# A change to a kernel

A Trainium2 kernel in raw Bass. Each change is traced through the code before it is run; then its result is given, and at the end why.

## The inputs

From the reference program:

~~~python
D_MODEL = 1024
BATCH = 1
SEQ = 512
DEPTH = 2
N_MIXERS = 2
N_A = (DEPTH + 1) // 2
N_B = DEPTH // 2
EPS = 1e-6
M_HEADS = 8
M_DV = D_MODEL // M_HEADS
M_DK = M_DV // 2
M_CHUNK = 128
GATE_CAP = 15.0
A_IN = 2 * M_HEADS * M_DK + 2 * D_MODEL + 2 * M_HEADS
G_CHUNK = 128
G_FFN = 4 * D_MODEL
G_HALF = G_FFN // 2
G_GROUP = 128
G_GROUPS = G_HALF // G_GROUP
FFN_HIDDEN = 4 * D_MODEL
DEPTH_2 = 1
Q_BLOCK = 128
H_A = 8
QK_NOPE = 128
QK_ROPE = 64
V_DIM = 128
Q_LORA = 256
KV_LORA = 128
ROPE_THETA = 10000.0
H_B = 16
KV_B = 4
GROUP = H_B // KV_B
HD_B = 64
WINDOW = 128
NUM_BUCKETS = 32
MAX_DISTANCE = 128
D_FF = 2816
CONV_W = 3
W_IN_SIZES = (Q_LORA, KV_LORA + QK_ROPE, H_B * HD_B, KV_B * HD_B, KV_B * HD_B, D_MODEL, D_MODEL)
W_IN_COLS = sum(W_IN_SIZES)
W_IN_SPLITS = tuple(int(s) for s in np.cumsum(W_IN_SIZES)[:-1])
_drawn_inputs = setup_inputs
def setup_inputs(seed=0):
    out = dict(first_inputs(seed))
    for name, value in second_inputs(seed + 1).items():
        if name != "x":
            out[name + "_2"] = value
    return out
def setup_inputs(seed=0):
    import zlib
    import numpy as np
    out = dict(_drawn_inputs(seed))
    spreads = {}
    factors = {'b_b_in': 7.853,
     'b_ln_g': 3.307,
     'b_ln_b': 8.0,
     'norm1_g_2': 5.248,
     'q_a_norm_g_2': 8.0,
     'kv_a_norm_g_2': 8.0,
     'sinks_2': 8.0,
     'conv_b_2': 19.99,
     'norm2_g_2': 7.882}
    for name, (base, spread) in spreads.items():
        noise = np.random.default_rng([zlib.crc32(name.encode()), seed]).standard_normal(out[name].shape)
        drawn = base * np.exp(spread * noise) if base else spread * noise
        out[name] = __import__('jax').numpy.asarray(drawn.astype(out[name].dtype))
    for name, factor in factors.items():
        out[name] = (out[name] * factor).astype(out[name].dtype)
    return out
~~~

## The kernel

This version passes the check below. Parts that the changes do not touch are left out, as marked.

~~~python
import math
from contextlib import ExitStack
import numpy as np
import concourse.bass as bass
from concourse import mybir
F32 = mybir.dt.float32
F32R = mybir.dt.float32r
I32 = mybir.dt.int32
ALU = mybir.AluOpType
ACT = mybir.ActivationFunctionType
AX = mybir.AxisListType.X
P = 128
S = 512
D = 1024
KB = D // P
NC = S // P
EPS = 1e-6
HID = 4 * D
# ... lines 19 to 21 left out
A_IN = 2 * HEADS * DK + 2 * D + 2 * HEADS
NSGU = 2 * D // P
QL, KVL, ROPE = 256, 128, 64
WH, WKV, WD, SPAN = 16, 4, 64, 384
W_IN2 = QL + KVL + ROPE + WH * WD + 2 * WKV * WD + 2 * D
DFF = 2816
FB = DFF // P
TILE = 2048
NEG = -1.0e30
ROWS = [[("ada_b", 96), ("b_b_in", 32)],
# ... lines 32 to 49 left out
NORMS = [("x0", 8), ("q_lat", 2), ("kv_lat", 1), ("fin", 1)]
NI = {name: i for i, (name, _) in enumerate(NORMS)}
# ... lines 52 to 59 left out
ADA_HEAD = 8
# ... lines 61 to 66 left out
def program(nc, A, out):
    ctx = ExitStack()
    with ctx:
# ... lines 70 to 89 left out
        def sem(name):
            if name not in sems:
                sems[name] = ctx.enter_context(nc.semaphore(name))
            return sems[name]
# ... lines 94 to 99 left out
        raw = [at(f"raw{i}", "RAW", [P, TILE], F32, i * 8192) for i in range(2)]
        w_hi = [at(f"w_hi{i}", "WHI", [P, TILE], F32R, i * 8192) for i in range(2)]
        w_lo = [at(f"w_lo{i}", "WLO", [P, TILE], F32R, i * 8192) for i in range(2)]
# ... lines 103 to 105 left out
        diag = at("diag", "S2", [P, S], F32, 2048)
        rs_sb = at("rs_sb", "C", [P, S])
        x_tok = at("x_tok", "Y", [P, NC, D])
        ada_head = [at(f"ada_head{i}", "GU"[i // 4], [P, KB, 256], F32, (i % 4) * 8192) for i in range(8)]
# ... lines 110 to 115 left out
        ones = sm("ones", [P, P])
        V = sm("vcols", [P, NCOL])
        mods = sm("mods", [P, 96])
        c_act = sm("c_act", [P, KB])
# ... lines 120 to 122 left out
        acc = sm("ada_acc", [P, 2, 256])
# ... lines 124 to 126 left out
        bank = [ctx.enter_context(nc.psum_tensor(f"bank{i}", [P, S], F32)) for i in range(8)]
        RS = bank[6]
        stat = bank[7][:, 0:NC]
        def col(name, i=0, n=1):
            return V[:, COL[name] + i:COL[name] + i + n]
# ... lines 132 to 141 left out
        v_tok = at("v_tok", "G", [P, NC, D], F32, 16384)
# ... lines 143 to 171 left out
        v_all = at("v_all", "G", [P, NC, 2 * D])
        u_T = at("u_T", "U", [P, NSGU, S])
        bin_bc = at("bin_bc", "Y", [P, 2 * D])
        lng_bc = at("lng_bc", "Y", [P, 2 * D], F32, 8192)
        lnb_bc = at("lnb_bc", "AD", [P, 2 * D])
# ... lines 177 to 196 left out
        vl = at("v_lat", "Y", [P, NC, D])
# ... lines 198 to 212 left out
        x_out = at("x_out", "Y", [P, NC, D])
# ... lines 214 to 220 left out
        def r3(slot, kc=KB):
            return raw[slot][:, 0:kc * 256].rearrange("p (k n) -> p k n", k=kc)
# ... lines 223 to 227 left out
        def f32(ap):
            return ap.bitcast(F32)
        @block.sync
        def _(sp):
            sp.dma_start(cst[:], A["cst"]).then_inc(sem("cst_in"), 16)
            for i, rows in enumerate(ROWS):
                r = 0
                for name, n in rows:
                    names = "abcd"[:len(A[name].shape)]
                    src = A[name].rearrange(" ".join(names) + " -> (" + " ".join(names) + ")")
                    src = src.rearrange("(r p) -> r p", p=P)
                    r0 = P if (name, n) == ("conv_w_2", 4) else 0
                    sp.dma_start(rows_sb[i][r:r + n, :], src[r0:r0 + n, :]).then_inc(sem("rows_in"), 16)
                    r += n
            xt = A["x"].rearrange("a (c p) d -> p (a c) d", p=P)
            for c in range(NC):
                sp.dma_start(x_tok[:, c, :], xt[:, c, :]).then_inc(sem("x_in"), 16)
            for a in range(ADA_HEAD):
                sp.dma_start(ada_head[a][:], cols(A["ada_w"][0], a * 256, 256)).then_inc(sem(f"ada_head{a // 2}"), 16)
            def tile_in(slot, dst, src, t):
                if t is not None:
                    sp.wait_ge(sem("split_done"), t - 1)
                sp.dma_start(dst, src).then_inc(sem(f"tile_in{slot}"), 16)
            w = A["a_w_in"][0]
            for s in range(2):
                tile_in(s, r3(s), cols(w, s * 256, 256), None)
            def a_in(i):
                for s in range(2):
                    tile_in(s, r3(s), cols(w, (2 * i + s + 2) * 256, 256), 2 * i + s + 2)
            sp.wait_ge(sem("ada_summed"), ADA_HEAD)
            sp.wait_ge(sem("gw_zero"), 1)
            for i in range(2):
                sp.dma_start(gw_raw[:, :, 32 * i:32 * i + 8], cols(w, A_IN - 16 + 8 * i, 8)).then_inc(sem("gates_in"), 16)
                sp.dma_start(b_gates[:, i:i + 1], A["a_b_if"][:, 8 * i:8 * i + 8].rearrange("o h -> h o"))\
                  .then_inc(sem("gates_in"), 16)
            loop(sp, 5, a_in)
            def n_tiles(w, t0, n, c0=0):
                def body(i):
                    for s in range(2):
                        tile_in(s, r3(s), cols(w, (2 * i + s) * 256 + c0, 256), t0 + 2 * i + s)
                loop(sp, n // 2, body)
            def ffn(i, t0):
                w1, w2 = A["ffn_w1"][i], A["ffn_w2"][i].rearrange("(g r) n -> r g n", r=D)
                def group(g):
                    for j in range(4):
                        tile_in(j % 2, r3(j % 2), cols(w1, g * 1024 + j * 256, 256), t0 + 8 * g + j)
                    rows = w2[:, bass.ds(g, 1), :].rearrange("r g n -> r (g n)")
                    for j in range(4):
                        tile_in(j % 2, r3(j % 2), cols(rows, j * 256, 256), t0 + 8 * g + 4 + j)
                loop(sp, 4, group)
            n_tiles(A["a_w_out"][0], T0["a_out"], 4)
            sp.wait_ge(sem("mix_out"), 8)
            sp.dma_start(relb[:], A["rel_bias_2"]).then_inc(sem("t5_in"), 16)
            sp.dma_start(onehot[:], A["onehot"]).then_inc(sem("t5_in"), 16)
            sp.dma_start(bandm[:], A["bandm"]).then_inc(sem("t5_in"), 16)
            ffn(0, T0["ffn0"])
            n_tiles(A["b_w_in"][0], T0["b_in"], 2, 2 * D)
            sp.wait_ge(sem("h_ready1"), 8 * BOUNDS["ffn0"] + 1)
            sp.dma_start(bin_bc[:], row_bc(A["b_b_in"][:, 2 * D:4 * D])).then_inc(sem("bin_in"), 16)
            n_tiles(A["b_w_in"][0], T0["b_in"] + 2, 6, 2 * D + 512)
# ... lines 288 to 296 left out
            w2 = A["b_w_out"][0].rearrange("(g r) n -> r g n", r=D)
# ... lines 298 to 310 left out
            for i in range(2):
                src = cols(A["w_q_b_2"][0], i * 768, 768)
                tile_in(i, raw[i][:, 0:1536].rearrange("p (k n) -> p k n", k=2), src, t0 + i)
            for i in range(2):
                tile_in(i, raw[i][:, 0:1024], A["w_kv_b_2"][0][:, i * 1024:i * 1024 + 1024], t0 + 2 + i)
# ... lines 316 to 330 left out
            for b0, nb in CONV:
# ... lines 332 to 336 left out
                for j in range(4):
                    src = down[:, b0:b0 + nb, j * 256:j * 256 + 256]
                    tile_in(j % 2, r3(j % 2, nb), src, t0 + j)
# ... lines 340 to 345 left out
        def _(pe):
            def evacuated(bk, q):
                pe.wait_ge(sem(f"evac{bk}"), q + 1)
            def tile(t, s, q, hi, lo, kc=KB, tok=False, ready=None):
                pe.wait_ge(sem("split_done"), t + 1)
                wh = w_hi[s][:, 0:kc * 256].rearrange("p (k n) -> p k n", k=kc)
                wl = w_lo[s][:, 0:kc * 256].rearrange("p (k n) -> p k n", k=kc)
                for b in range(2):
                    evacuated(2 * s + b, q)
                    for half in range(2 if tok else 1):
                        for k in range(kc):
                            if b == 0 and half == 0:
                                for which, n in ready or []:
                                    pe.wait_ge(which, n + k + 1)
                            if tok:
                                c = 2 * b + half
                                ab = [(hi[:, k, c * P:c * P + P], wh[:, k]), (hi[:, k, c * P:c * P + P], wl[:, k]),
                                      (lo[:, k, c * P:c * P + P], wh[:, k])]
                                o = bank[2 * s + b][:, half * 256:half * 256 + 256]
                            else:
                                bs = slice(b * P, b * P + P)
                                ab = [(wh[:, k, bs], hi[:, k]), (wh[:, k, bs], lo[:, k]), (wl[:, k, bs], hi[:, k])]
                                o = bank[2 * s + b][:]
                            for j, (x, y) in enumerate(ab):
                                mm = pe.matmul(o, x, y, start=(k == 0 and j == 0), stop=(k == kc - 1 and j == 2))
                    mm.then_inc(sem("block_done"), 1)
            def ada_mm(a, s):
                pe.wait_ge(sem("ada_summed"), a + 1)
                for j in range(2):
# ... lines 375 to 380 stand in the diff
                        continue
                    pe.wait_ge(sem("sq_ready"), SQ0[name] + b + 1)
                    for c in range(NC):
                        mm = pe.matmul(stat[:, c:c + 1], sq[:, c * P:c * P + P], ones[:, 0:1],
                                       start=(b == 0 and c == 0), stop=(b == len(blocks) - 1 and c == NC - 1),
                                       skip_group_check=True)
                    mm.then_inc(sem("sq_used"), 1)
            def spread(name, out=None, dg=None):
                pe.wait_ge(sem("diag_ready"), NI[name] + 1)
                pe.matmul(RS[:] if out is None else out, ones[:], (diag if dg is None else dg)[:],
                          start=True, stop=True).then_inc(sem("rs_ready"), 1)
            def sums(half, n, sq, first=True, last=True):
                pe.wait_ge(sem(f"sq_ready{half}"), n + 1)
                for c in range(2):
                    mm = pe.matmul(bank[4 * half][:, c:c + 1], sq[:, half * HALF + c * P:half * HALF + c * P + P],
                                   ones[:, 0:1], start=(first and c == 0), stop=(last and c == 1), skip_group_check=True)
                mm.then_inc(sem(f"sq_used{half}"), 1)
            def x_sums(name, half, blocks=range(KB)):
                for b in blocks:
                    sums(half, 9 * BOUNDS[name] + 1 + b, T[b % 2], b == 0, b == KB - 1)
            def spread_half(half, n):
                pe.wait_ge(sem(f"diag_ready{half}"), n + 1)
                pe.matmul(bank[4 * half][:, 0:HALF], ones[:], diag[:, half * HALF:half * HALF + HALF],
                          start=True, stop=True).then_inc(sem(f"rs_ready{half}"), 1)
            def pair(t, q, hi, lo, ready=None, between=None):
                for half in range(2):
                    hs = slice(half * HALF, half * HALF + HALF)
                    for m in range(4):
                        s, b = m // 2, m % 2
                        if half == 0:
                            pe.wait_ge(sem("split_done"), t + s + 1)
                            evacuated(m, q)
                        wh, wl = (w[s][:, 0:KB * 256].rearrange("p (k n) -> p k n", k=KB) for w in (w_hi, w_lo))
# ... lines 414 to 449 left out
            def gate_step(t):
# ... lines 451 to 474 left out
                if t == 10:
                    pe.wait_ge(sem("gate_funcs"), 3)
                    pe.wait_ge(sem("nm_copied"), 8)
                    for a, src in enumerate([s8, lf8, em8]):
                        for c in range(NC):
                            o = 64 + (a * NC + c) * 8
                            pe.transpose(bank[7][:, o:o + 8], src[:, c * P:c * P + P], ident[0:8, 0:8])
# ... lines 482 to 486 left out
            def mixer():
# ... lines 488 to 510 left out
                def numerator(c):
# ... lines 512 to 515 left out
                    for hg in range(2):
                        pe.wait_ge(sem("m_p"), 2 * c + hg + 1)
                        for j in range(4):
# ... lines 519 to 521 left out
                            mm = pe.matmul(bank[7][:, 216 + h:217 + h], T[hg][:, j * P:j * P + P], ones[:, 0:1],
                                           start=True, stop=True)
                        mm.then_inc(sem("m_num"), 1)
                def to_state(c):
# ... lines 526 to 529 left out
                    for pair in range(4):
# ... lines 531 to 533 left out
                        mm = pe.matmul(bank[7][:, 224 + pair:225 + pair], k_p, ones[:, 0:1], start=True, stop=True)
# ... lines 535 to 544 left out
                to_state(0)
                numerator(0)
                for c in range(NC):
                    if c + 1 < NC:
                        scores(c + 1)
                        from_state(c + 1)
                    if c + 1 < NC - 1:
                        to_state(c + 1)
                    turn_hh(c)
                    if c + 1 < NC:
                        numerator(c + 1)
            pe.wait_ge(sem("cst_in"), 16)
            pe.wait_ge(sem("rows_in"), 16 * sum(len(r) for r in ROWS))
            c0 = 0
            for i, rows in enumerate(ROWS):
                n = sum(k for _, k in rows)
                mm = pe.transpose(bank[4][:, c0:c0 + n], rows_sb[i][0:n, :], ident[0:n, 0:n])
                c0 += n
            mm.then_inc(sem("cols_ready"), 1)
            pe.wait_ge(sem("ones_set"), 1)
            pe.wait_ge(sem("x_in"), 16 * NC)
            for b in range(KB):
                if b >= 4:
                    pe.wait_ge(sem("x_copied"), b - 3)
                for c in range(NC):
                    mm = pe.transpose(bank[b % 4][:, c * P:c * P + P], x_tok[:, c, b * P:b * P + P], ident)
# ... lines 571 to 580 stand in the diff
                    ada_mm(ADA_HEAD + 2 * i + s, s)
                    gate_step(2 * i + s)
            mixer()
            t0, q0 = T0["a_out"], N0["a_out"] // 4
            pe.wait_ge(sem("mix_out"), 2 * NC)
            for i in range(2):
                tile(t0 + i, i % 2, q0 + i // 2, h_hi, h_lo, ready=None)
                ada_mm(20 + i, i % 2)
            pe.wait_ge(sem("t5_in"), 48)
            pe.matmul(bank[6][0:WH, :], relb[:], onehot[:], start=True, stop=True).then_inc(sem("t5_mm"), 1)
            def last_ada():
                for i in range(2, 4):
                    ada_mm(20 + i, i % 2)
                pe.wait_ge(sem("ada_added"), 1)
            boundary("a_out", t0 + 2, q0 + 1, h_hi, h_lo, before_second=last_ada)
            def ffn(name, first, ada):
                t0, q0 = T0[name], N0[name] // 4
                def group(g, ada=ada, last=False, after=None):
                    if after:
                        pair(t0, q0, h_hi, h_lo, after, second_norm(after))
                    for j in range(2 if after else 0, 6 if last else 8):
                        up = j < 4
                        ready = None
                        if j == 4:
                            ready = [(sem("ffn_g"), G0[name] + 4 + 8 * g)]
                        tile(t0 + 8 * g + j, j % 2, q0 + 4 * g + j // 2, h_hi if up else g_hi, h_lo if up else g_lo,
                             ready=ready)
                        if ada and (not last or j < 2):
                            ada_mm(22 + 8 * g + j, j % 2)
# ... lines 610 to 617 left out
            for half in range(2):
                for s in range(2):
                    m = 2 * s + half
                    if half == 0:
                        pe.wait_ge(sem("split_done"), t0 + s + 1)
                    evacuated(m, q0)
                    wh, wl = (w[s][:].rearrange("p (k n) -> p k n", k=KB) for w in (w_hi, w_lo))
# ... lines 625 to 675 left out
            for c in range(NC):
                mm = pe.matmul(bank[4][:, c:c + 1], T[2][:, c * P:c * P + P], ones[:, 0:1], start=(c == 0),
# ... lines 678 to 682 left out
            def low(s, t, jobs, ready):
                nonlocal n
                pe.wait_ge(sem("split_done"), t + 1)
# ... lines 686 to 694 left out
            for i in range(2):
                wh, wl = (w[i][:, 0:1536].rearrange("p (k n) -> p k n", k=2) for w in (w_hi, w_lo))
# ... lines 697 to 699 left out
            for i in range(2):
                wh, wl = (w[i][:, 0:1024].rearrange("p (h d) -> p h d", h=4) for w in (w_hi, w_lo))
# ... lines 702 to 810 left out
        def _(act):
            def done(s, b, q):
                act.wait_ge(sem("block_done"), 4 * q + 2 * s + b + 1)
            def w_split(u, s, n):
                act.wait_ge(sem(f"tile_in{s}"), 16 * (u + 2))
                act.wait_ge(sem("block_done"), n)
                act.activation(w_hi[s][:], raw[s][:], ACT.Copy).then_inc(sem("hi_done"), 1)
            def step_end(u, s, q):
                w_split(u, s, 4 * q + 2 * s + 2)
            def ada_in(a, layer, piece):
                act.wait_ge(sem("ada_summed"), a)
                act.dma_start(ada_raw[:], cols(A["ada_w"][layer], piece * 256, 256)).then_inc(sem("ada_in"), 16)
            def h_split(shift):
                for b in range(KB):
                    act.wait_ge(sem("hs_ready"), b + 1)
                    act.activation(h_hi[:, b], T[b % 4][:], ACT.Identity, bias=mods[:, shift + b:shift + b + 1])\
# ... lines 827 to 835 left out
            def boundary(name, u, q, y, shift):
# ... lines 837 to 839 left out
                def rs_out(half, n):
                    act.wait_ge(sem(f"rs_ready{half}"), n + 1)
# ... lines 842 to 852 left out
                def hi(half, blocks):
                    for b in blocks:
# ... lines 855 to 858 left out
                        else:
                            i = act.activation(o, x, ACT.Identity, bias=mods[:, shift + b:shift + b + 1])
# ... lines 861 to 887 left out
            act.activation(c_act[:], col("c", 0, KB), ACT.Silu).then_inc(sem("c_act"), 1)
# ... lines 889 to 897 left out
            for s in range(2):
                act.wait_ge(sem(f"tile_in{s}"), 16)
                act.activation(w_hi[s][:], raw[s][:], ACT.Copy).then_inc(sem("hi_done"), 1)
            ada_in(ADA_HEAD, 0, ADA_HEAD)
            h_split(0)
            def a_in(i, kind, i0):
                for s in range(2):
                    q = i + i0
                    for b in range(2):
                        done(s, b, q)
                        src = bank[2 * s + b]
                        m = 2 * s + b
                        if kind == "q":
                            x = act.activation(qT[:, m], src[:], ACT.Copy)
                        elif kind == "k":
                            x = act.activation(kT[:, m], src[:], ACT.Copy, scale=DK ** -0.5)
                        elif kind == "v":
                            x = act.activation(v_tok[:, 2 * b:2 * b + 2, bass.ds((2 * i + s) * 256, 256)],
                                               src[:].rearrange("p (c n) -> p c n", c=2), ACT.Copy)
                        else:
                            x = act.activation(gate_o[:, bass.ds(4 * i + m, 1), :].rearrange("p a n -> p (a n)"),
                                               src[:], ACT.Sigmoid)
# ... lines 920 to 925 left out
                    act.wait_ge(sem("gates_in"), 64)
# ... lines 927 to 1053 left out
            for i in range(4):
                for s in range(2 if i else 0):
                    for b in range(2):
                        done(s, b, q0 + i)
                        m = 2 * s + b
                        src, scale = bank[m][:], 1.0
# ... lines 1060 to 1065 left out
                        act.activation(dst, src, ACT.Copy, scale=scale).then_inc(sem(f"evac{m}"), 1)
# ... lines 1067 to 1085 left out
            def gates(i, low=False):
                for s in range(2):
# ... lines 1088 to 1092 left out
                    if not low:
                        step_end(u0 + 4 + i, s, q0 + 4 + i)
                        continue
                    act.wait_ge(sem(f"tile_in{s}"), 16 * (u0 + 4 + i + 2))
                    done(s, 1, q0 + 4 + i)
                    for x, y in zip(parts(w_hi[s]), by_part(raw[s])):
                        act.activation(x, y, ACT.Copy)
                    act.drain().then_inc(sem("hi_done"), 1)
# ... lines 1101 to 1174 left out
                            for b in range(2):
                                act.wait_ge(sem(f"evac{b}"), q0 + i + 2)
                                act.activation(T[b][:], T[b][:], ACT.Silu).then_inc(sem("conv_silu"), 1)
                        else:
                            for b in range(2):
                                act.wait_ge(sem("conv_prod"), b0 + 2 * i + b + 1)
                                act.activation(g_hi[:, bass.ds(2 * i + b, 1), :].rearrange("p a n -> p (a n)"),
                                               T[2 + b][:], ACT.Copy).then_inc(sem("conv_hi"), 1)
                        step_end(u0 + i, s, q0 + i)
                loop(act, nb // 2, ups)
                u0, q0 = u0 + nb // 2, q0 + nb // 2
                for j in range(4):
                    if gi == len(CONV) - 1:
                        y_squares(j % 2, [X[:, 2 * j + b] for b in range(2)])
                    if gi < len(CONV) - 1 or j < 2:
                        step_end(u0 + j // 2, j % 2, q0 + j // 2)
                u0, q0 = u0 + 2, q0 + 2
            for b in range(KB):
                act.wait_ge(sem("res_turned"), b + 1)
                act.activation(x_out[:, :, b * P:b * P + P], bank[b % 4][:].rearrange("p (c n) -> p c n", c=NC), ACT.Copy)\
                   .then_inc(sem("out_copied"), 1)
        @block.vector
        def _(dve):
            def done(s, b, q):
                dve.wait_ge(sem("block_done"), 4 * q + 2 * s + b + 1)
# ... lines 1200 to 1206 stand in the diff
                    if k == 0:
                        i = dve.tensor_scalar(o, src[:, k], c_act[:, 0:1], None, ALU.mult)
# ... lines 1209 to 1215 stand in the diff
                                  V[:, bass.ds(COL["ada_b"] + 2 * a, 2)], ALU.add)
# ... lines 1217 to 1232 stand in the diff
                                             ALU.add, ALU.subtract).then_inc(sem("h_ready"), 1)
                for b in range(KB):
                    dve.scalar_tensor_tensor(T[b % 4][:], X[:, b], gain[:, b:b + 1], RS[:], ALU.mult, ALU.mult)\
                       .then_inc(sem("hs_ready"), 1)
                    if b:
                        rest(b - 1)
                rest(KB - 1)
            def boundary(name, q, y, add, y_gain_, gain, shift):
                kb_ = BOUNDS[name]
                two = name != "out2"
                hs = [slice(half * HALF, half * HALF + HALF) for half in range(2)]
                def y_out(half, m):
                    if half:
                        done(m // 2, m % 2, q)
                    else:
                        dve.wait_ge(sem("half_done"), PAIRS[name + " last"] + m + 1)
                    src = bank[4 * half + m][:, hs[half]]
                    if add:
                        i = dve.tensor_tensor(y[m][:, hs[half]], y[m][:, hs[half]], src, ALU.add)
                    else:
                        i = dve.tensor_copy(y[m][:, hs[half]], src)
                    if half == 0:
                        i.then_inc(sem(f"evac{m}"), 1)
                    dve.drain().then_inc(sem("y_ready"), 1)
                def y_sum(half, m):
# ... lines 1258 to 1264 left out
                def variance(half, n_sq):
                    dve.wait_ge(sem(f"sq_used{half}"), n_sq)
                    dve.tensor_scalar(var[:, 2 * half:2 * half + 2], bank[4 * half][:, 0:2], 1.0 / D, EPS, ALU.mult, ALU.add)\
                       .then_inc(sem(f"var_ready{half}"), 1)
                def diagonal(half, n):
                    dve.wait_ge(sem(f"pow_done{half}"), n + 1)
                    dve.tensor_tensor(diag[:, hs[half]].rearrange("p (c t) -> p c t", c=2),
                                      ident.unsqueeze(1).broadcast_to([P, 2, P]),
                                      rstd[:, 2 * half:2 * half + 2].unsqueeze(2).broadcast_to([P, 2, P]), ALU.mult)\
                       .then_inc(sem(f"diag_ready{half}"), 1)
                def merge(half, blocks):
                    for b in blocks:
# ... lines 1277 to 1281 left out
                        if half and b % 2:
                            i.then_inc(sem("x_term"), 1)
                            continue
# ... lines 1285 to 1287 left out
                def h_parts(half, blocks):
                    def rest(b):
                        dve.wait_ge(sem(f"hi_ready{half}"), 8 * kb_ + b + 1)
                        shift_b = 0.0 if shift is None else mods[:, shift + b:shift + b + 1]
                        dve.scalar_tensor_tensor(h_lo[:, b, hs[half]], T[b % 4][:, hs[half]], shift_b,
                                                 f32(h_hi[:, b, hs[half]]), ALU.add, ALU.subtract)\
# ... lines 1294 to 1308 left out
                variance(0, 9 * kb_ + 1)
                y_sum(1, 0)
                diagonal(0, 2 * kb_)
# ... lines 1312 to 1314 left out
                if two:
# ... lines 1316 to 1321 left out
                    variance(0, 9 * kb_ + 9)
                    variance(1, 9 * kb_ + 1)
                    diagonal(0, 2 * kb_ + 1)
                    diagonal(1, 2 * kb_)
# ... lines 1326 to 1329 left out
                    variance(1, 9 * kb_ + 9)
                    diagonal(1, 2 * kb_ + 1)
                    rs_out(1, 2 * kb_ + 1)
                else:
# ... lines 1334 to 1339 left out
                    variance(1, 9 * kb_ + 1)
                    diagonal(1, 2 * kb_)
                    rs_out(1, 2 * kb_)
                h_parts(1, range(KB))
                dve.wait_ge(sem("split_done"), T0[NEXT[name]] + 2)
            def h_gain(j, layer, k, scale0):
                g = col("norm_g", (layer * 4 + k) * 8, 8)
                dve.scalar_tensor_tensor(hcol[:, j], mods[:, scale0:scale0 + 8], 1.0, g, ALU.add, ALU.mult)
            def y_gain(j, layer, k, gate0):
                dve.tensor_tensor(ycol[:, j], mods[:, gate0:gate0 + 8], col("norm_g", (layer * 4 + k) * 8, 8), ALU.mult)
            y_count = [0]
            def y_block(s, b, q, y, add, squared=False, first=False, last=False):
                done(s, b, q)
                m = 2 * s + b
                if add:
                    dve.tensor_tensor(y, y, bank[m][:], ALU.add).then_inc(sem(f"evac{m}"), 1)
                else:
                    dve.tensor_copy(y, bank[m][:]).then_inc(sem(f"evac{m}"), 1)
                if not squared:
                    return
                dve.drain().then_inc(sem("y_ready"), 1)
                y_count[0] += 1
                dve.wait_ge(sem("y_squared"), y_count[0])
                if first:
                    i = dve.tensor_copy(sqa[:], T[m][:])
                else:
                    i = dve.tensor_tensor(sqa[:], sqa[:], T[m][:], ALU.add)
                if last:
                    i.then_inc(sem("sq_ready"), 1)
            for b in range(4):
                dve.sem_inc(sem(f"evac{b}"), 1)
            dve.sem_inc(sem("ffn_g"), 4)
            dve.sem_inc(sem("conv_g"), 2)
            dve.memset(neghalf[:], -0.5)
            dve.memset(ones[:], 1.0)
            dve.drain().then_inc(sem("ones_set"), 1)
            dve.wait_ge(sem("cols_ready"), 1)
# ... lines 1377 to 1393 stand in the diff
                        ada_sum(ADA_HEAD, 0, ada_raw, (sem("ada_in"), 16))
                    else:
                        ada(ADA_HEAD + 2 * (i + i0) + s, s)
                    if gate:
                        for b in range(2):
                            m = 2 * s + b
                            dve.wait_ge(sem(f"evac{m}"), i + i0 + 2)
                            x = gate_o[:, bass.ds(4 * i + m, 1), :].rearrange("p a n -> p (a n)")
                            dve.tensor_scalar(x, x, V[:, bass.ds(COL["a_hnorm_g"] + 4 * i + m, 1)], None, ALU.mult)
                    w_rest(i + i0, s)
                    gate_step(2 * (i + i0) + s)
            def gate_step(t):
                if t == 1:
                    dve.wait_ge(sem("gw_hi"), 1)
                    dve.tensor_scalar(b_gates[:], b_gates[:], 1.0 / CAP, None, ALU.mult)
                    dve.tensor_tensor(gw_lo[:], gw_raw[:], f32(gw_hi[:]), ALU.subtract).then_inc(sem("gw_split"), 1)
                if t == 2:
                    dve.memset(C_bd[:], 0.0)
                    dve.memset(n_bd[:], 0.0)
                    dve.memset(m_prev[:, 0:1], 0.0)
                if t == 5:
                    dve.wait_ge(sem("gate_funcs"), 1)
                    dve.tensor_scalar(lf8[:], lf8[:], CAP, None, ALU.mult)
                    dve.tensor_scalar(s8[:], s8[:], CAP, None, ALU.mult)
                    dve.drain()
                    dve.scalar_tensor_tensor(b8[:], lf8[:], -1.0, lf8[:], ALU.mult, ALU.min).then_inc(sem("gate_args"), 1)
                if t == 6:
                    dve.wait_ge(sem("gate_funcs"), 2)
                    dve.scalar_tensor_tensor(lf8[:], lf8[:], 0.0, b8[:], ALU.min, ALU.subtract)
                    dve.drain()
                    for c in range(NC):
                        cs = slice(c * P, c * P + P)
                        dve.tensor_tensor_scan(b8[:, cs], ones[0:8, :], lf8[:, cs], 0.0, ALU.mult, ALU.add)
                    dve.drain()
                    dve.tensor_tensor(s8[:], s8[:], b8[:], ALU.subtract)
                    for c in range(NC):
# ... lines 1430 to 1432 left out
                        dve.tensor_tensor_scan(m8[:, cs], ones[0:8, :], s8[:, cs], m_prev[:, c:c + 1], ALU.mult, ALU.max)
# ... lines 1434 to 1437 left out
                if t == 7:
                    dve.scalar_tensor_tensor(em8[:], b8[:], -1.0, m8[:], ALU.mult, ALU.subtract)
# ... lines 1440 to 1461 left out
            ada_add(19, 1)
# ... lines 1463 to 1496 left out
            for c in range(NC):
# ... lines 1498 to 1546 left out
                for hg in range(2):
                    dve.wait_ge(sem("m_hi"), 2 * c + hg + 1)
                    dve.tensor_tensor(h_lo[:, hg:8:2, cs], v4(T[2 + hg]), f32(h_hi[:, hg:8:2, cs]),
                                      ALU.subtract).then_inc(sem("mix_out"), 1)
            u0, q0 = T0["a_out"] // 2, N0["a_out"] // 4
            for i in range(2):
                if i == 0:
                    ada_sum(20, 0, ada_raw, (sem("ada_in"), 16 * 13))
# ... lines 1555 to 1558 left out
                w_rest(u0, i)
# ... lines 1560 to 1563 left out
            ada_add(23, 1)
# ... lines 1565 to 1570 left out
            def ffn(name, with_ada, y_gain_, gain, shift):
# ... lines 1572 to 1574 left out
                def rest(m, j, n_hi, hs=slice(0, S)):
                    dve.wait_ge(sem("ffn_ghi"), n_hi)
                    y = 2 * j + m % 2
                    return dve.tensor_tensor(g_lo[:, y, hs], T[m][:, hs], f32(g_hi[:, y, hs]), ALU.subtract)
                def group(g, last=False, first=False):
                    if first:
                        for half in range(2):
                            for m in range(4):
# ... lines 1583 to 1585 left out
                                if half and m % 2:
                                    w_rest(u0, m // 2)
                    for j in range(2 if first else 0, 6 if last else 8):
                        s, q = j % 2, q0 + 4 * g + j // 2
                        if with_ada and (not last or j < 2):
                            if first and j == 2:
                                ada_sum(24, 0, ada_raw, (sem("ada_in"), 16 * 17))
                            else:
                                ada(22 + 8 * g + j, s)
                        if with_ada and last and j == 2:
                            ada_add(47, 1)
# ... lines 1597 to 1602 left out
                        w_rest(u0 + 4 * g + j // 2, s)
# ... lines 1604 to 1627 left out
            for s in range(2):
                w_rest(u0, s)
            dve.wait_ge(sem("v_gelu"), 4)
            def b_in_v(i):
                for s in range(2):
# ... lines 1633 to 1637 left out
                    w_rest(u0 + i, s)
# ... lines 1639 to 1643 left out
            def b_in_u(i):
# ... lines 1645 to 1651 left out
                w_rest(u0 + 4 + i, 0)
                dve.wait_ge(sem("ln_pow"), i + 1)
                dve.tensor_scalar(v, v, bn2[:, 0:1], rstd[:, 0:1], ALU.subtract, ALU.mult)
                dve.drain()
                dve.tensor_tensor(v, v, lng_bc[:], ALU.mult).then_inc(sem("ln_scaled"), 1)
                w_rest(u0 + 4 + i, 1)
# ... lines 1658 to 1666 left out
            def sgu_rest(g):
                dve.wait_ge(sem("sgu_hi"), g + 1)
                dve.tensor_tensor((h_lo if g < 8 else g_lo)[:, g % 8], u_T[:, g], f32((h_hi if g < 8 else g_hi)[:, g % 8]),
                                  ALU.subtract).then_inc(sem("sgu_split"), 1)
# ... lines 1671 to 1681 left out
            for i in range(6):
# ... lines 1683 to 1686 left out
                w_rest(u0 + i // 2, s)
            boundary("b_out", q0 + 3, [Y[:, b] for b in range(4, KB)], True, ycol[:, 2], hcol[:, 3], 48 + 24)
            ffn("ffn1", False, ycol[:, 3], col("norm1_g_2", 0, 8), None)
# ... lines 1690 to 1692 left out
            for i in range(4):
                for s in range(2):
                    w_rest(u0 + i, s)
# ... lines 1696 to 1701 left out
            src = pos_f
            for part in PI_PARTS:
                dve.scalar_tensor_tensor(ang_r[:], ang_k[:], -part, src[:], ALU.mult, ALU.add)
                dve.drain()
                src = ang_r
# ... lines 1707 to 1711 left out
            def gates(i):
                for s in range(2):
                    w_rest(u0 + 4 + i, s)
            loop(dve, 3, gates)
            for s in range(2):
                dve.wait_ge(sem("hi_done"), T0["low"] + s + 1)
                for x, y, hi in zip(parts(w_lo[s]), by_part(raw[s]), parts(w_hi[s])):
                    dve.tensor_tensor(x, y, f32(hi), ALU.subtract)
                dve.drain().then_inc(sem("split_done"), 1)
            rs("q_lat", QL)
            for j in range(2):
                dve.scalar_tensor_tensor(qlat[:, j], qlat[:, j], col("q_a_norm_g_2", j), RS[:], ALU.mult, ALU.mult)\
                   .then_inc(sem("lat_normed"), 1)
            rs("kv_lat", KVL, bank[4][:, 0:NC], diag2)
            dve.scalar_tensor_tensor(ckv[:, 0], ckv[:, 0], col("kv_a_norm_g_2"), bank[5][:], ALU.mult, ALU.mult)\
               .then_inc(sem("lat_normed"), 1)
            for j in range(3):
# ... lines 1729 to 1731 left out
                dve.tensor_tensor(o, x, f32(hi), ALU.subtract).then_inc(sem("lat_split"), 1)
            for t in range(4):
                w_rest(T0["low"] // 2 + t // 2, t % 2)
# ... lines 1735 to 1801 left out
            for b in range(KB):
                dve.wait_ge(sem("mix_hi"), b + 1)
                dve.tensor_tensor(h_lo[:, b], sig[:, b], f32(h_hi[:, b]), ALU.subtract).then_inc(sem("mixed"), 1)
            u0, q0 = T0["out2"] // 2, N0["out2"] // 4
            for i in range(2):
                for b in range(2):
                    y_block(i, b, q0, X[:, 2 * i + b], True, True, i == b == 0)
                w_rest(u0, i)
            boundary("out2", q0 + 1, [X[:, b] for b in range(4, KB)], True, None, col("norm2_g_2", 0, 8), None)
            u0, q0 = T0["conv"] // 2, N0["conv"] // 4
            for gi, (b0, nb) in enumerate(CONV):
                def ups(i, u0=u0, q0=q0, b0=b0):
                    for s in range(2):
# ... lines 1815 to 1824 left out
                        if s == 1:
# ... lines 1826 to 1829 left out
                            for b in range(2):
                                dve.wait_ge(sem("conv_hi"), b0 + 2 * i + b + 1)
                                gh, gl = (x[:, bass.ds(2 * i + b, 1), :].rearrange("p a n -> p (a n)") for x in (g_hi, g_lo))
                                dve.tensor_tensor(gl, T[2 + b][:], f32(gh), ALU.subtract).then_inc(sem("conv_g"), 1)
                        w_rest(u0 + i, s)
# ... lines 1835 to 1837 left out
                for j in range(4):
# ... lines 1839 to 1841 left out
                    if not last or j < 2:
                        w_rest(u0 + j // 2, j % 2)
                u0, q0 = u0 + 2, q0 + 2
            rs("fin", D)
            for b in range(KB):
                if b >= 4:
                    dve.wait_ge(sem("res_turned"), b - 3)
                dve.scalar_tensor_tensor(T[b % 4][:], X[:, b], col("final_norm_g_2", b), RS[:], ALU.mult, ALU.mult)\
                   .then_inc(sem("res_ready"), 1)
        @block.gpsimd
        def _(pool):
            def power(n_done):
                pool.wait_ge(sem("var_ready"), n_done)
                pool.tensor_tensor(rstd[:], var[:], neghalf[:, 0:NC], ALU.pow).then_inc(sem("pow_done"), 1)
            def boundary(name, t):
                kb_ = BOUNDS[name]
                hs = slice(HALF, S)
                def half_power(half, n):
                    pool.wait_ge(sem(f"var_ready{half}"), n + 1)
                    c = slice(2 * half, 2 * half + 2)
                    pool.tensor_tensor(rstd[:, c], var[:, c], neghalf[:, 0:2], ALU.pow).then_inc(sem(f"pow_done{half}"), 1)
                def w_rest(s):
                    pool.wait_ge(sem("hi_done"), t + s + 1)
                    pool.tensor_tensor(w_lo[s][:], raw[s][:], f32(w_hi[s][:]), ALU.subtract).then_inc(sem("split_done"), 1)
                half_power(0, 2 * kb_)
                if name == "out2":
                    w_rest(0)
                    half_power(1, 2 * kb_)
                    w_rest(1)
                    return
                w_rest(0)
                half_power(0, 2 * kb_ + 1)
                half_power(1, 2 * kb_)
                w_rest(1)
                for i in range(4):
                    b = 2 * i + 1
                    pool.wait_ge(sem("x_term"), 4 * kb_ + i + 1)
                    pool.tensor_tensor(X[:, b, hs], X[:, b, hs], T[3][:, hs], ALU.add).then_inc(sem("x_odd"), 1)
                half_power(1, 2 * kb_ + 1)
            pool.wait_ge(sem("x_turned"), KB)
# ... lines 1882 to 1887 stand in the diff
            boundary("a_out", T0["ffn0"])
            boundary("ffn0", T0["b_in"])
            for c in range(NC):
                pool.wait_ge(sem("ln_var"), c + 1)
                pool.tensor_tensor(rstd[:, 0:1], var[:, 0:1], neghalf[:, 0:1], ALU.pow).then_inc(sem("ln_pow"), 1)
                pool.wait_ge(sem("ln_scaled"), c + 1)
                pool.tensor_tensor(v_all[:, c], v_all[:, c], lnb_bc[:], ALU.add).then_inc(sem("v_normed"), 1)
            boundary("b_out", T0["ffn1"])
            boundary("ffn1", T0["in2"])
            for i in (2, 3):
                power(i)
            boundary("out2", T0["conv"])
            power(4)
NAMES = ["x", "c", "norm_g", "ada_w", "ada_b", "ffn_w1", "ffn_w2", "a_w_in", "a_b_if", "a_hnorm_g", "a_w_out", "b_w_in",
         "b_b_in", "b_ln_g", "b_ln_b", "b_ws", "b_bs", "b_w_out", "positions_2", "norm1_g_2", "w_in_2", "q_a_norm_g_2",
         "w_q_b_2", "kv_a_norm_g_2", "w_kv_b_2", "rel_bias_2", "sinks_2", "w_out_2", "norm2_g_2", "w_up_2", "conv_w_2",
         "conv_b_2", "w_down_2", "final_norm_g_2"]
def constants():
    eye = np.eye(P, dtype=np.float32)
    upper = np.triu(np.ones((P, P), np.float32))
    keep_neg = np.where(upper > 0, np.float32(0), np.float32(NEG))
    rot = np.zeros((P, P), np.float32)
    half = ROPE // 2
    for h in range(0, P, ROPE):
        for i in range(half):
            rot[h + half + i, h + i] = -1.0
# ... lines 1914 to 1924 left out
def kernel(**inputs):
# ... lines 1926 to 1933 left out
    out = nc.dram_tensor("result", (1, S, D), F32, kind="ExternalOutput").ap()
# ... lines 1935 to 1937 left out
~~~

## The check

Each version is built for the chip and then run in the instruction-level simulator with its race detector on. The run must end, and the outputs must be finite and agree with the reference within bounds. A version can fail by a data race, a semaphore race, a deadlock, NaN or inf, wrong values, a read of memory that it has not written, or a refusal by the build. The simulator fills memory that was never written with NaN and refuses most reads of bytes that still belong to an earlier tile. The race detector takes semaphore waits and drains, with what follows from them, as order. Queue order serves between TensorE's matmuls and transposes, except in the row-tile case below; on another engine it does not order a compute instruction's write after an earlier compute instruction's read, whatever the distance. It also counts as data races, when nothing orders them, two engines on one PSUM bank and 32-partition quadrant, reads included; two matmuls from different row tiles of one tiling mode into one bank and quadrant; and two Pool instructions in which different Q7 cores both read or both write the same 16 partitions, the cores being counted from each operand's start partition. A wait on an engine's compute instruction covers its earlier compute instructions. Most reads of SBUF or PSUM bytes last written under another tensor's name are refused, padding included.

## Change 1, to the kernel above

~~~diff
--- before.py
+++ after.py
@@ -375,6 +375,21 @@
                     mm = pe.matmul(bank[4 + s][:, j:j + 1], acc[:, s, j * P:j * P + P],
                                    ones[:, 0:1], start=True, stop=True)
                 mm.then_inc(sem("ada_mm"), 1)
+            def ada_head_mm(a):
+                for j in range(2):
+                    o = bank[4 + a % 2][:, 2 * (a // 2) + j:2 * (a // 2) + j + 1]
+                    if a % 2 == 0:
+                        if j == 0:
+                            pe.wait_ge(sem("ada_summed"), a + 1)
+                        mm = pe.matmul(o, acc[:, (a // 2) % 2, j * P:j * P + P], ones[:, 0:1], start=True, stop=True)
+                        continue
+                    if j == 0:
+                        pe.wait_ge(sem("c_act"), 1)
+                        pe.wait_ge(sem(f"ada_head{a // 2}"), 32)
+                    for k in range(KB):
+                        mm = pe.matmul(o, ada_head[a][:, k, j * P:j * P + P], c_act[:, k:k + 1], start=(k == 0),
+                                       stop=(k == KB - 1))
+                mm.then_inc(sem("ada_mm"), 1)
             def stats(name, blocks, skip=lambda b: False):
                 for b, sq in enumerate(blocks):
                     if skip(b):
@@ -571,10 +586,16 @@
                 mm.then_inc(sem("x_turned"), 1)
                 if b:
                     stats("x0", [T[k % 2] for k in range(KB)], lambda k, b=b: k != b - 1)
+                if b == 5:
+                    ada_head_mm(0)
+                if b == 6:
+                    ada_head_mm(1)
             stats("x0", [T[k % 2] for k in range(KB)], lambda k: k != KB - 1)
-            for a in range(ADA_HEAD):
-                ada_mm(a, a % 2)
+            for a in range(2, 6):
+                ada_head_mm(a)
             spread("x0")
+            for a in range(6, ADA_HEAD):
+                ada_head_mm(a)
             for i in range(6):
                 for s in range(2):
                     tile(2 * i + s, s, i, h_hi, h_lo, tok=i in (2, 3), ready=[(sem("h_ready"), 0)] if i == s == 0 else None)
@@ -1200,7 +1221,7 @@
             def w_rest(u, s):
                 dve.wait_ge(sem("hi_done"), 2 * u + s + 3)
                 dve.tensor_tensor(w_lo[s][:], raw[s][:], f32(w_hi[s][:]), ALU.subtract).then_inc(sem("split_done"), 1)
-            def ada_sum(a, s, src, arrived):
+            def ada_sum(a, s, src, arrived, pieces=1):
                 dve.wait_ge(*arrived)
                 for k in range(KB):
                     o = acc[:, s, :]
@@ -1209,7 +1230,7 @@
                     else:
                         dve.drain()
                         i = dve.scalar_tensor_tensor(o, src[:, k], c_act[:, k:k + 1], o, ALU.mult, ALU.add)
-                i.then_inc(sem("ada_summed"), 1)
+                i.then_inc(sem("ada_summed"), pieces)
             def ada_add(a, s):
                 dve.wait_ge(sem("ada_mm"), a + 1)
                 dve.tensor_tensor(mods[:, bass.ds(2 * a, 2)], bank[4 + s][:, 0:2],
@@ -1217,16 +1238,19 @@
             def ada(a, s):
                 ada_sum(a, s, ada_raw, (sem("ada_in"), 16 * (a - ADA_HEAD + 1)))
                 ada_add(a - 1, 1 - s)
-            def rs(name, n_feat, st=stat, dg=diag):
-                i = NI[name]
+            def variance(name, n_feat, st=stat):
                 dve.wait_ge(sem("sq_used"), SQ0[name] + dict(NORMS)[name])
                 dve.tensor_scalar(var[:], st, 1.0 / n_feat, EPS, ALU.mult, ALU.add).then_inc(sem("var_ready"), 1)
-                dve.wait_ge(sem("pow_done"), i + 1)
+            def diagonal(name, dg=diag):
+                dve.wait_ge(sem("pow_done"), NI[name] + 1)
                 dve.tensor_tensor(dg[:].rearrange("p (c t) -> p c t", c=NC), ident.unsqueeze(1).broadcast_to([P, NC, P]),
                                   rstd[:].unsqueeze(2).broadcast_to([P, NC, P]), ALU.mult).then_inc(sem("diag_ready"), 1)
-                dve.wait_ge(sem("rs_ready"), i + 1)
+            def rs(name, n_feat, st=stat, dg=diag):
+                variance(name, n_feat, st)
+                diagonal(name, dg)
+                dve.wait_ge(sem("rs_ready"), NI[name] + 1)
             def make_h(gain, shift):
-                rs("x0", D)
+                dve.wait_ge(sem("rs_ready"), 1)
                 def rest(b):
                     dve.wait_ge(sem("hi_ready"), b + 1)
                     dve.scalar_tensor_tensor(h_lo[:, b], T[b % 4][:], mods[:, shift + b:shift + b + 1], f32(h_hi[:, b]),
@@ -1377,17 +1401,23 @@
             dve.tensor_copy(V[:], bank[4][:, 0:NCOL])
             dve.drain().then_inc(sem("cols_copied"), 1)
             dve.wait_ge(sem("c_act"), 1)
-            for a in range(ADA_HEAD):
-                ada_sum(a, a % 2, ada_head[a], (sem(f"ada_head{a // 2}"), 32))
-                if a:
-                    ada_add(a - 1, 1 - a % 2)
-            ada_add(ADA_HEAD - 1, 1)
+            for a in range(0, ADA_HEAD, 2):
+                if a >= 4:
+                    dve.wait_ge(sem("ada_mm"), a - 3)
+                ada_sum(a, (a // 2) % 2, ada_head[a], (sem(f"ada_head{a // 2}"), 32), 2)
+                if a == 4:
+                    variance("x0", D)
+            diagonal("x0")
+            dve.wait_ge(sem("ada_mm"), ADA_HEAD)
+            m = [x[:, 0:2 * ADA_HEAD].rearrange("p (q o t) -> p q o t", o=2, t=2) for x in (mods, col("ada_b", 0, 96))]
+            for o in range(2):
+                dve.tensor_tensor(m[0][:, :, o], bank[4 + o][:, 0:ADA_HEAD].rearrange("p (q t) -> p q t", t=2),
+                                  m[1][:, :, o], ALU.add)
             dve.drain()
             h_gain(0, 0, 0, 8)
-            for s in range(2):
-                w_rest(-1, s)
             dve.drain()
             make_h(hcol[:, 0], 0)
+            dve.wait_ge(sem("split_done"), 2)
             def a_in(i, i0=0, gate=False):
                 for s in range(2):
                     if i + i0 == 0 and s == 0:
@@ -1882,6 +1912,9 @@
             pool.memset(gw_raw[:], 0.0).then_inc(sem("gw_zero"), 1)
             pool.wait_ge(sem("ones_set"), 1)
             power(1)
+            for s in range(2):
+                pool.wait_ge(sem("hi_done"), s + 1)
+                pool.tensor_tensor(w_lo[s][:], raw[s][:], f32(w_hi[s][:]), ALU.subtract).then_inc(sem("split_done"), 1)
             for c in range(NC):
                 pool.wait_ge(sem("m_var"), c + 1)
                 pool.tensor_tensor(rms8[:], msv[:], neghalf[:, 0:8], ALU.pow).then_inc(sem("m_pow"), 1)
~~~

### Trace

1. Hunks in order.
 - PE `ada_head_mm(a)`: banks 4 and 5, columns 2*(a//2)+j; reads `acc`, `ada_head[a]`, `c_act`; waits `ada_summed`, `c_act`, `ada_head{n}`; increments `ada_mm`.
 - PE start: calls placed at b==5, b==6, before `spread("x0")` (2 to 5) and after it (6, 7).
 - DVE `ada_sum` gets `pieces`, the increment of `ada_summed`.
 - `rs` is split into `variance` and `diagonal`; `make_h` keeps only a wait on `rs_ready`.
 - DVE head: sums only for a=0,2,4,6; two strided adds into `mods`; `w_rest(-1,s)` removed; a wait for `split_done` 2 after `make_h`.
 - Pool: the two first `w_lo` splits, after `power(1)`.

2. Semaphore values of the head. DVE sums a=0 into slot 0 (`ada_summed` 2), a=2 into slot 1 (4), a=4 into slot 0 (6), a=6 into slot 1 (8). PE waits a+1: 1, 3, 5, 7, each met only after the matching sum. `ada_mm` reaches 8 after piece 7. The later `ada_mm(8)` waits `ada_summed` 9, supplied by the unchanged `ada_sum(ADA_HEAD, 0, ...)` with its default 1; its `ada_add` waits `ada_mm` 9. The totals are those of the old code.

3. Is `acc` overwritten while PE reads it? At a=4 the DVE waits `ada_mm` 1, so piece 0 (slot 0) is done. At a=6 it waits 3, so pieces 0, 1 and 2 are done, and piece 2 used slot (2//2)%2 = 1. Piece 8 rewrites slot 0 after the wait for `ada_mm` 8. All reuse is ordered, and the drain before each accumulating operation covers same-engine reads.

4. Could the new placement form a cycle? PE at b=5 needs `ada_summed` 1, for which DVE needs `cols_ready`, `c_act` and `ada_head0` only. PE at b=6 needs `c_act` and two DMAs. PE then finishes the squares; their production is in omitted ACT lines, and no printed DVE dependence enters there. DVE at a=4 needs piece 0, which is earlier than the rest of the transposes. `variance` needs all 8 `sq_used`, which PE gives before piece 2. DVE at a=6 needs piece 2, which needs 3, already 4. PE pieces 4 and 5 need 5, already 6. `spread` needs `diag_ready`, which follows sum 6 and `pow_done` 1. Pieces 6 and 7 follow with `ada_summed` already 8. No cycle appears.

5. PSUM. Bank 4 first holds the transposed columns, read by `dve.tensor_copy(V[:], bank[4]...)`. Piece 0 waits for a DVE sum issued after that copy and its drain, so the write is ordered. Bank 5 has no earlier reader. The final DVE adds read banks 4 and 5 after `ada_mm` 8. The next write there, `ada_mm(8)`, waits `ada_summed` 9, which comes after both adds. `variance` reads bank 7 only after the last stats matmul; PE meanwhile writes banks 4 and 5, then 6.

6. Can `start=True` destroy a partial sum? The Trainium skill's PSUM page says first_mm clears bits over the bank and its written quadrants, not data. In bank 5, j=0 runs k=0..7 to its end before j=1 starts, and finished columns keep their data. Bank 4 has only single-matmul groups. The open stats group lies in bank 7, untouched by the interleaved pieces. The sums survive.

7. Values. Odd piece: the stationary operand is `ada_head[a][:, k, 128 columns]`, the moving operand `c_act[:, k:k+1]`, so the result is the sum over k and p, equal to the old multiply, add and ones reduction. Shapes are K=128, M=128, N=1, all fp32.
 For `mods`, index 4q+2o+t equals 2a+t with a=2q+o. The bank column is 2q+t. For a=7: q=3, o=1, bank 5 columns 6 and 7, `mods` 14 and 15. Both views are [P,4,2], with one PSUM input. The bias view starts at `COL["ada_b"]`, as in `ada_add`. The drain before `h_gain` covers its read.

8. PE now reads odd `ada_head` tiles after `ada_summed` may be 8. Who may overwrite them? SP's wait for 8 releases `gw_raw` and `b_gates`; ACT's wait releases `ada_raw`. `gw_raw` is memset by Pool after `x_turned` alone, which would already have raced with the old DVE sums had it shared these bytes. The placements of `ada_raw` and `b_gates` are left out; `lnb_bc`, 8192 bytes at "AD", suggests an own region of exactly the `ada_raw` size, but that stays unseen. G and U users such as `qT` and `v_tok` follow `block_done` of a tile matmul issued after piece 7, and such a wait covers earlier PE instructions. Each odd read itself waits `ada_head{a//2}` 32, the full count of two DMAs.

9. The moved weight split. Pool waits `hi_done` 1 and 2, then writes `w_lo[0]` and `w_lo[1]`. SP's tile t=2 waits `split_done` 1 before replacing `raw[0]`, and t=3 waits 2; both cover Pool's read. PE tiles 0 and 1 wait 1 and 2. The next ACT write of `w_hi` waits `block_done`, after PE's wait on Pool. The operation has the form of the Pool split in `boundary`, all SBUF and 128 partitions from 0, so the core assignment does not shift.

10. Two engines now increment `split_done` early. May a DVE increment stand in for Pool's? DVE's first `w_rest(0,0)` is issued only after `dve.wait_ge(sem("split_done"), 2)`, so the values stay ordered. Could that wait hang? `make_h` needs ACT's `hi_ready`; ACT issues both `hi_done` activations before `h_split`, and Pool, behind its waits for `x_turned` and `ones_set`, needs those plus `var_ready` 1, given in the sum loop. It ends.

11. Earlier statistics. `var` is written after `sq_used` 8, `rstd` follows `ones_set` and `var_ready`, and `diag` follows `pow_done`. `diag` in S2 is written earlier than before, though after all stats and, by `cols_ready`, after the row transposes; its other tenants are left out. `make_h` writes `T[b%4]` after DVE's own wait for `sq_used` 8. It reads RS after `rs_ready` 1, whose only earlier producer is `spread("x0")`.
 The inner `variance` and `diagonal` of `boundary` are local names, and the later `rs` calls pass `st` and `dg` through.

12. Is `then_inc(..., 2)` on a DVE operation allowed? The skill's overview says compute semaphores increment by 1, while the passing code uses `dve.sem_inc(..., 4)`, a different instruction. The Trainium skill does not say that an engine update of 2 is refused. It remains a small risk. No wait sits between the two values in a harmful way.

13. Weighing: no printed line leads to a fault. The riskiest new access is PE's direct read of odd `ada_head` tiles and its writes to banks 4 and 5, closed by the 32-count waits and by `dve.wait_ge(sem("ada_mm"), ADA_HEAD)`. What remains is the unseen placement of `ada_raw` and the increment of 2. The forecast is that the version will pass.

Verdict before the run: it passes the check (chance of passing: 88 in 100).

### Result

The version failed with a data race.

~~~text
RaceCondition: Single-core race (core 0)
READ(ada_head7_77) without proper synchronization with prior op WRITE(b_gates_102) that updates gates_in to 32, but this READ only waited on gates_in >= 0. The prior op is SDMA packets on HWDGE queue of SP (qSPDynamicHW) engines 0,1,2,3,4,5,6,7 (#29 on engine 0).
Prior Instruction I-205 :  SP DMACopy out=[dt.float32@b_gates_102_set:[[2, 8], [1, 1]]] in=[dt.float32@in_a_b_if_set:[[1, 8], [1, 1]]] queue=qSPDynamicHW mode=Copy oob_is_err=True cce_op=AluOpType.bypass single_packet=False ant_dge_precooked=True  update:S[gates_in]+=16
Current Instruction I-857 :  PE Matmult wait:S[ada_head3]>=32 out=[dt.float32@bank5_set+6:[[512, 128], [1, 1]]] in=[dt.float32@c_act_88_set:[[8, 128], [1, 1]], dt.float32@ada_head7_77_set:[[2048, 128], [1, 128]]] start_tensor_calc=True stop_tensor_calc=False tile_size=(128, 128) tile_position=(0, 0) 
~~~

## Trying a fix

The message pairs the first matmul of `ada_head_mm(7)` (I-857, reading `ada_head7`, output `bank5` column 6, waiting on `ada_head3` 32) with the earlier SP DMA into `b_gates` (I-205, `gates_in`). The two tiles thus share bytes; `b_gates` has its placement in a left-out line. SP issues that DMA after `ada_summed` 8, and the change lets `ada_sum` of a=6 give 8 with `pieces` 2, though no DVE sum reads `ada_head[7]` any more. PE reads it later, after `spread("x0")`. Step 8 named the release but treated it as harmless. The repair must order SP after piece 7. `ada_mm` 8 is that event, and by piece 6's wait on `ada_summed` 7 it covers the DVE sums. ACT's `ada_raw` likely has its own region, since it is still refilled while `v_tok` and the FFN are live.

~~~diff
--- before.py
+++ after.py
@@ -255,5 +255,5 @@
                 for s in range(2):
                     tile_in(s, r3(s), cols(w, (2 * i + s + 2) * 256, 256), 2 * i + s + 2)
-            sp.wait_ge(sem("ada_summed"), ADA_HEAD)
+            sp.wait_ge(sem("ada_mm"), ADA_HEAD)
             sp.wait_ge(sem("gw_zero"), 1)
             for i in range(2):
~~~

With `ada_mm` 8 in front of them, the gate DMAs follow every matmul and every sum that reads an `ada_head` tile. No cycle should arise: SP has already issued the head pieces, `x` and the first two weight tiles, and PE reaches piece 7 without gates or later tiles. The ninth `ada_mm` increment follows the counted ones on PE. The main remaining risk is the unseen place of `ada_raw`, whose ACT wait stays at `ada_summed` 8. Chance of passing: 87 in 100.

The patched version passed the check.

The run confirms that waiting for `ada_mm` 8 closes the race and that no fault shows behind it; the patched version was not run on a chip. It is a cure, and the change stays whole. The gate DMAs give up their overlap with the PE pieces that follow sum 6. That `ada_raw` has its own region is the try's guess at a left-out line; the pass does not print the placement.

## Why change 1 failed

The check takes semaphore waits and drains as order, and a count orders a later write only after the reads that come before its counted increments. In the passing kernel DVE itself read all eight tiles, and the eighth increment of `ada_summed` followed the read of `ada_head[7]`. A chip could be harmed: the Trainium skill's overview has unsynchronised engines, so the DMA may land before the matmul reads, giving wrong `mods` (not run on a chip).

The trace in hindsight. Step 8 reached the right place and let it go. It asked who may overwrite the odd tiles, named "SP's wait for 8 releases `gw_raw` and `b_gates`", and then, of these two, argued only about `gw_raw` and its memset. That argument says nothing of `b_gates`, whose placement it set aside as unseen. Its closing remark, that each odd read waits `ada_head{a//2}` 32, proves arrival and not protection from a later write.

The printed wait gave a strong hint. `gw_zero` already orders the memset, so a further wait for `ADA_HEAD` sums before these DMAs most plausibly guards bytes of the head's tiles. Step 2 had the number, 8 after a=6, and step 4 had pieces 6 and 7 running with 8 already reached, but neither was carried through to SP's DMA into `b_gates`. "The totals are those of the old code" was true while the meaning of the total had changed.

Step 13's closing wait on `ada_mm` stands on DVE and does not hold back SP's gate DMAs, and its list of what remained unseen leaves out `b_gates`. Step 12's worry about an increment of 2 did not materialise: the patched version keeps it and passes.

To carry over. When reads move to another engine and a semaphore whose count used to follow them keeps its total, recheck every wait on that semaphore, on every queue, for whether its value still follows the last moved read. A wait that guards a buffer's reuse should be presumed to mean that the bytes are shared, even where the placement is not shown.
